# A change to a kernel

A Trainium2 kernel in Tile. Each change is traced through the code before it is run; then its result is given, and at the end why.

## The inputs

From the reference program:

~~~python
D_MODEL = 1024
BATCH = 1
SEQ = 512
DEPTH = 1
PLE_DIM = 256
D_FF = 2816
N_HEADS = 8
N_KV_HEADS = 2
HEAD_DIM = 64
HEADS_PER_GROUP = N_HEADS // N_KV_HEADS
NSA_WIDTH = N_HEADS * HEAD_DIM
KV_WIDTH = N_KV_HEADS * HEAD_DIM
S5_WIDTH = D_MODEL - NSA_WIDTH
S5_GROUP = 16
S5_GROUPS = S5_WIDTH // S5_GROUP
S5_STATE = 64
CMP_LEN = 32
CMP_STRIDE = 16
CMP_HIDDEN = 256
SEL_BLOCK = 64
SEL_TOPK = 16
WINDOW = 512
Q_BLOCK = 128
ROPE_THETA = 10000.0
RMS_EPS = 1e-6
NEG = -1e30
BIG = 1e9
IN_COLS = NSA_WIDTH + 6 * KV_WIDTH + 3 * N_HEADS + S5_WIDTH
kernel_name = "hybrid_nsa_s5_macaron_block"
~~~

The reference program's inputs, by name, type and shape:

~~~text
x: float32 [1, 512, 1024]
p: float32 [1, 1, 512, 256]
norm_ffn1: float32 [1, 1024]
ffn1_w1: float32 [1, 1024, 2816]
ffn1_w3: float32 [1, 1024, 2816]
ffn1_w2: float32 [1, 2816, 1024]
norm_mix: float32 [1, 1024]
w_in: float32 [1, 1024, 1816]
cmp_pe_k: float32 [1, 32, 64]
cmp_pe_v: float32 [1, 32, 64]
cmp_wk1: float32 [1, 2048, 256]
cmp_wk2: float32 [1, 256, 64]
cmp_wv1: float32 [1, 2048, 256]
cmp_wv2: float32 [1, 256, 64]
s5_a_re: float32 [1, 32, 64]
s5_a_im: float32 [1, 32, 64]
s5_log_dt: float32 [1, 32]
s5_b_re: float32 [1, 32, 64, 16]
s5_b_im: float32 [1, 32, 64, 16]
s5_c_re: float32 [1, 32, 16, 64]
s5_c_im: float32 [1, 32, 16, 64]
s5_d: float32 [1, 32, 16]
s5_w_glu: float32 [1, 512, 512]
s5_b_glu: float32 [1, 512]
w_out: float32 [1, 1024, 1024]
norm_ffn2: float32 [1, 1024]
ffn2_w1: float32 [1, 1024, 2816]
ffn2_w3: float32 [1, 1024, 2816]
ffn2_w2: float32 [1, 2816, 1024]
norm_ple: float32 [1, 1024]
w_ple_gate: float32 [1, 1024, 1024]
w_ple: float32 [1, 256, 1024]
norm_final: float32 [1024]
~~~

## The kernel

This version passes the check below. Parts that the changes do not touch are left out, as marked.

~~~python
import math
from contextlib import ExitStack, nullcontext
import numpy as np
import concourse.bass as bass
import concourse.tile as tile
from concourse import mybir
from concourse._compat import with_exitstack
F32 = mybir.dt.float32
FR = mybir.dt.float32r
BF = mybir.dt.bfloat16
I32 = mybir.dt.int32
AF = mybir.ActivationFunctionType
OP = mybir.AluOpType
AX = mybir.AxisListType
D_MODEL = 1024
SEQ = 512
PLE_DIM = 256
D_FF = 2816
KT = D_MODEL // 128
FT_N = D_FF // 128
CHUNKS = [range(0, 6), range(6, 12), range(12, 17), range(17, 22)]
UNIT = 1024
NEG = -1e30
MAGIC = 12582912.0
LOG2E = 1.4426950408889634
NG = 32
GC = 4
NCH = NG // GC
def _ffn_order():
    order = []
    for c, fl in enumerate(CHUNKS):
        order.append(("up", fl[0]))
        if c:
            order.append(("down", c - 1))
        order.extend(("up", f) for f in fl[1:])
    order.append(("down", len(CHUNKS) - 1))
    return order
FFN_ORDER = _ffn_order()
def _unit_widths():
    w = []
    def ffn():
        for kind, i in FFN_ORDER:
            w.extend([UNIT, UNIT] if kind == "up" else [UNIT] * len(CHUNKS[i]))
# ... lines 44 to 53 left out
UNIT_W = _unit_widths()
UNIT_OFF = np.concatenate([[0], np.cumsum(UNIT_W)]).tolist()
@with_exitstack
def block_kernel(ctx: ExitStack, tc: tile.TileContext, a: dict, out: bass.AP):
    nc = tc.nc
    V, S, G, PE = nc.vector, nc.scalar, nc.gpsimd, nc.tensor
    PS = bass.MemoryType.PSUM
    pers = ctx.enter_context(tc.tile_pool(name="pers", bufs=1, side="right"))
    ring = ctx.enter_context(tc.tile_pool(name="ring", bufs=1, side="right"))
    psum = ctx.enter_context(tc.tile_pool(name="psum", bufs=2, space=PS))
    dram = ctx.enter_context(tc.tile_pool(name="dram", bufs=1, space=bass.MemoryType.DRAM))
    def pad(pool, n):
        if n:
            pool.tile([128, n // 4], F32, name="pad", bufs=1)
    def bank(tag, shape=(128, 512), dt=F32):
        return psum.tile(list(shape), dt, tag=tag, name="ps_" + tag)
    h = pers.tile([128, KT, SEQ], F32, name="h")
    pad(pers, PADS[0])
    xv = a["xT"].rearrange("(k p) t -> p k t", p=128)
    gains = pers.tile([128, 4, KT], F32, name="gains")
    raws, loads = {}, {}
    def load_unit(i, q, parts=None):
        w = UNIT_W[i]
        raw = ring.tile([128, UNIT], F32, tag="raw", name="raw", bufs=4)
        src = a["wpack"][128 * UNIT_OFF[i]:128 * UNIT_OFF[i + 1]]
        raws[i] = raw
        if parts is None:
            loads[i] = q.dma_start(raw[:, :w], src.rearrange("(p c) -> p c", c=w))
            return None
        src = src.rearrange("(n p c) -> n p c", p=128, n=len(parts))
        return [lambda c=c, i=i: q.dma_start(raw[:, c], src[i]) for i, c in enumerate(parts)]
    PARTS = [slice(i * 256, i * 256 + 256) for i in range(UNIT // 256)]
# ... lines 86 to 95 left out
    ident = pers.tile([128, 128], F32, name="ident")
    nc.sync.dma_start(ident, a["ident"])
    identb = pers.tile([128, 128], BF, name="identb")
    G.tensor_copy(identb, ident)
    ones = pers.tile([128, 128], F32, name="ones")
    G.memset(ones, 1.0)
    pinned = tc.keep_in_program_order
    def mm(o, lhsT, rhs, start, stop, **kw):
        return PE.matmul(o, lhsT, rhs, start=start, stop=stop, **kw)
    unit_i = [0]
    wz = ring.tile([128, UNIT], FR, tag="hi", name="wz", bufs=3)[:, :SEQ // 2].bitcast(BF)
    V.memset(wz, 0.0)
    cold = bank("D")
    for i in range(COLD):
        pinned(mm(cold, wz[:, :128], wz, True, True))
    def unit(raw_only=False, keep=None, q=nc.scalar, after=None, at=None):
        i = unit_i[0] if at is None else at
        if at is None:
            unit_i[0] += 1
        w = UNIT_W[i]
        if i not in raws:
            load_unit(i, q)
        raw = raws.pop(i)
        if raw_only:
            return raw
        return split(raw, (slice(0, w),), keep, after)
    def free(i):
        return i
    def split_parts(raw, parts, keep=None, after=None, kept=free):
        pool, n = (keep, 5) if keep else (ring, 3)
        hi = pool.tile([128, UNIT], FR, tag="hi", name="hi", bufs=n)
        lo = pool.tile([128, UNIT], FR, tag="lo", name="lo", bufs=n)
        for c in parts:
            p, q = S.copy(hi[:, c], raw[:, c]), None
            with tc.issue_after(after.ins) if after else nullcontext():
                q = V.tensor_tensor(lo[:, c], raw[:, c], hi[:, c].bitcast(F32), OP.subtract)
            kept(p), kept(q)
            yield hi, lo
    def split(raw, parts=(slice(0, UNIT),), keep=None, after=None, kept=free):
        return list(split_parts(raw, parts, keep, after, kept))[-1]
    def mm3(o, wh, wl, xh, xl, first, last, kept=free):
        kept(mm(o, wh, xh, first, False))
        kept(mm(o, wh, xl, False, False))
        kept(mm(o, wl, xh, False, last))
    xpool = ctx.enter_context(tc.tile_pool(name="xpool", bufs=1))
    npool = ctx.enter_context(tc.tile_pool(name="npool", bufs=1, side="right"))
    class Norm:
        def __init__(self, gi, pool):
            self.gi = gi
            self.xh = pool.tile([128, KT, SEQ], FR, tag="xh", name="xh")
            self.xl = pool.tile([128, KT, SEQ], FR, tag="xl", name="xl")
            self.acc = npool.tile([128, SEQ], F32, tag="acc", name="acc", bufs=1)
        def split_k(self, k):
            g = gains[:, self.gi, k:k + 1]
            p = self.scaled = S.activation(self.xh[:, k, :], h[:, k, :], AF.Copy, scale=g)
            self.last = V.scalar_tensor_tensor(self.xl[:, k, :], h[:, k, :], g, self.xh[:, k, :].bitcast(F32),
                                               OP.mult, OP.subtract)
            return p, self.last
        def square(self, k, adder, tmp=None):
            if k == 0:
                return S.activation(self.acc, h[:, k, :], AF.Square)
            else:
                sq = tmp(k) if tmp else npool.tile([128, SEQ], F32, tag="sq", name="sq", bufs=1)
                S.activation(sq, h[:, k, :], AF.Square)
                adder.tensor_tensor(self.acc, self.acc, sq, OP.add)
        def feed(self, k):
            self.split_k(k)
            self.square(k, V)
        def quarter(self, r, c):
            return [[x[:, 4 * r + k, 256 * c:256 * c + 256] for x in (self.xh, self.xl)] for k in range(4)]
        def finish(self, pin=False):
            self.ri, pb = rsqrt_rows([self.acc], 4, pin)
            self.rb = npool.tile([128, SEQ], F32, tag="rb", name="rb", bufs=1)
            self.copied = V.tensor_copy(self.rb, pb)
    class Scaled(Norm):
        def __init__(self, gi, pool):
            self.gi = gi
            self.acc = npool.tile([128, SEQ], F32, tag="acc", name="acc", bufs=1)
        def feed(self, k):
            self.square(k, V)
        def spread(self, tmp, xpool, pool, pb):
            self.rb = pb
            self.xh, self.xl = (xpool.tile([128, KT, SEQ], FR, tag=n, name=n) for n in ("xh", "xl"))
            xs = [tmp() for _ in range(KT // 2)]
            def row(k):
                return xs[k // 2][:, k % 2]
            def scale(k):
                pinned(V.scalar_tensor_tensor(row(k), h[:, k, :], gains[:, self.gi, k:k + 1], pb, OP.mult, OP.mult))
                S.copy(self.xh[:, k], row(k))
# ... lines 185 to 190 left out
            def quarter(r, c, i):
                return xs[2 * r + i][:, :, 256 * c:256 * c + 256]
            def combine(n, a, b, op):
                t = tmp().rearrange("p a (b c) -> p (a b) c", c=256)
                with tc.issue_after(self.last.ins):
                    for i in range(2):
                        V.tensor_tensor(t[:, 2 * i:2 * i + 2], a(i), b(i), op)
                hi = pool.tile([128, 4, 256], FR, name=f"sh{n}")
                lo = pool.tile([128, 4, 256], FR, name=f"sl{n}")
                S.copy(hi, t)
                V.tensor_tensor(lo, t, hi.bitcast(F32), OP.subtract)
                return [(hi[:, k], lo[:, k]) for k in range(4)], lambda i: t[:, 2 * i:2 * i + 2]
# ... lines 203 to 208 left out
    def rsqrt_rows(parts, nb, pin=False, beside=None):
        steps = rsqrt_steps(parts, nb, pin, beside=beside)
        next(steps)
        return next(steps)
    def rsqrt_steps(parts, nb, pin=False, pin_last=False, beside=None):
        st = bank("D", (128, 4))[:, :nb] if isinstance(parts, list) else parts
# ... lines 215 to 219 left out
        ms, ri, t = (npool.tile([128, 4], F32, tag=n, name=n, bufs=2)[:, :nb] for n in ("ms", "ri", "nt"))
# ... lines 221 to 229 left out
        dg = npool.tile([128, 4, 128], F32, tag="dg", name="dg")[:, :nb]
# ... lines 231 to 242 left out
    def dump_h():
        for k in range(KT):
            nc.sync.dma_start(out.rearrange("(k p) t -> p k t", p=128)[:, k, :], h[:, k, :])
    negh = pers.tile([128, 4], F32, name="negh")
    G.memset(negh, -0.5)
    def ffn(nrm, done, pools, plain, bg=None, first=None):
        wait = next(bg) if bg else None
        fast = bg is None
        with ExitStack() as fctx:
            hp, fp, cp, xp = pools
            hid, ahead = {}, []
            def hidden(f, t3):
                hq = hp.tile([128, 2, SEQ], FR, tag="hq", name="hq")
                hh, hl = hq[:, 0], hq[:, 1]
                if fast or f >= plain:
                    S.copy(hh, t3)
                else:
                    V.tensor_copy(hh, t3)
                V.tensor_tensor(hl, t3, hh.bitcast(F32), OP.subtract)
                hid[f] = (hh, hl)
            def up_fast(f):
# ... lines 264 to 266 left out
                s13 = cp.tile([128, 2, 512], F32, tag="s13", name="s13", bufs=1)
# ... lines 268 to 270 left out
                aa = xp.tile([128, 2, 512], FR, tag="aa", name="aa")
# ... lines 272 to 275 left out
                s24 = cp.tile([128, 2, 512], F32, tag="s24", name="s24", bufs=1)
# ... lines 277 to 282 left out
                def product(o, w, half, x, first):
                    for k in range(4):
                        sl = slice(512 * half + k * 128, 512 * half + (k + 1) * 128)
                        for i, (a_, b_) in enumerate(((0, 0), (0, 1), (1, 0))):
                            mm(o, w[a_][:, sl], x[k][b_], first and k + i == 0, k == 3 and i == 2,
                               skip_group_check=True)
                def copied(n, o):
                    t = cp.tile([128, 256], F32, tag=n, name=n)
                    S.copy(t, o)
                    return t
# ... lines 293 to 296 left out
                def seventh():
                    product(zy[:, lo], u1, 0, nrm.t[2], True)
                    p[7] = copied("p7", zy[:, lo])
                def fifth():
                    product(zz[:, lo], u1, 1, nrm.t[0], False)
                    p[5] = copied("p5", zz[:, lo])
# ... lines 303 to 308 left out
                t1 = fp.tile([128, SEQ], F32, tag="t1", name="t1")
                t3 = fp.tile([128, SEQ], F32, tag="t3", name="t3")
                e = cp.tile([128, 256], F32, tag="e", name="e")
# ... lines 312 to 322 left out
            def paced(t3):
                if bg and wait is not None:
                    state["step"] = pace.tile([128, 1], F32, tag="step", name="step", bufs=3)
                    V.tensor_copy(state["step"], t3[:, 0:1])
            def renorm(k):
                row = k, k + KT // 2
                xs = [fp.tile([128, SEQ], F32, tag=n, name="xr") for n in ("t1", "t3")]
                raw = ring.tile([128, 2, SEQ], F32, tag="raw", name="xraw", bufs=4)
# ... lines 331 to 337 left out
                t = xp.tile([128, 4, 256], F32, tag="aa", name="xt")
                sums = [xp.tile([128, 4, 256], FR, name=f"{n}{k}") for n in ("sh", "sl")]
# ... lines 340 to 350 left out
                def part(f, j, w, k, i):
                    sl = slice(k * 128, (k + 1) * 128)
                    x_ = (nrm.xh, nrm.xl, nrm.xh)[i]
                    pinned(mm(z[f][j], w[i // 2][:, sl], x_[:, k, :], k + i == 0, k == KT - 1 and i == 2))
                def row(fs, k):
                    for f, j, w, n in ((0, 0, w00, 3), (0, 1, w01, 2), (1, 0, w10, 2)):
                        for i in range(n if f in fs else 0):
                            part(f, j, w, k, i)
# ... lines 359 to 369 left out
            def gate(f, z):
                t1 = fp.tile([128, SEQ], F32, tag="t1", name="t1")
                t3 = fp.tile([128, SEQ], F32, tag="t3", name="t3")
                S.activation(t1, z[0], AF.Silu)
                V.tensor_tensor(t3, t1, z[1], OP.mult)
                hidden(f, t3)
                paced(t3)
            def up(f):
# ... lines 378 to 390 left out
                if f == 0:
                    ahead.append(split(unit(True), kept=pinned))
                    p = pinned(nrm.square(0, V))
                    with tc.issue_after(p.ins):
                        for k in range(1, KT):
                            nrm.square(k, V, lambda k: fp.tile([128, SEQ], F32, tag=("t1", "t3")[k % 2], name="sq"))
# ... lines 397 to 401 left out
                t1 = fp.tile([128, SEQ], F32, tag="t1", name="t1")
                t3 = fp.tile([128, SEQ], F32, tag="t3", name="t3")
# ... lines 404 to 433 left out
            for kind, i in FFN_ORDER:
                if kind == "up":
                    up(i)
                    for _ in range(4):
                        if wait is not None and i >= wait:
                            wait = next(bg, None)
                else:
                    if bg and i == 1:
                        xp, cp = xp(fctx)
                    down(CHUNKS[i], i == len(CHUNKS) - 1, renorm if bg and i == 1 else None)
    s5i = dram.tile([128, NG, 256], F32, tag="s5i", name="s5i")
    fd, cd, sd = (s5i[:, :, i:j] for i, j in ((0, 128), (128, 192), (192, 256)))
    s5o = dram.tile([128, NG, 256], F32, tag="s5o", name="s5o")
    md, gd = (s5o[:, :, i:j] for i, j in ((0, 128), (128, 256)))
    r8 = pers.tile([128, NG], F32, name="r8")
    def s5_constants(sp, late_pool):
        yield 3
        if True:
            def paced(by=None):
                seen = late_pool.tile([128, 1], F32, tag="seen", name="seen")
                return tc.issue_after(G.tensor_copy(seen, state["step"] if by is None else by).ins)
            def t32(name, n=1):
                return sp.tile([128, n, NG], F32, name=name) if n > 1 else sp.tile([128, NG], F32, name=name)
            def late(dst, src):
                with tc.issue_after(loads[7].ins):
                    nc.scalar.dma_start(dst, src)
            prm = t32("prm", 3)
            late(prm, a["s5_prm"])
            bx = sp.tile([128, 2, NG, 16], F32, tag="bx", name="bx")
            late(bx, a["s5_b"])
            cx = sp.tile([128, 2, NG, 16], F32, name="cx")
            late(cx, a["s5_c"])
            dk = sp.tile([16, NG], F32, name="dk")
            late(dk, a["s5_dT"])
            sgn = late_pool.tile([128, 2], F32, name="sgn")
# ... lines 469 to 471 left out
            def exp(dst, src, w):
                xc, kk, f, p = (sp.tile([128, w], F32, tag=f"ex{i}", name=f"ex{i}") for i in range(4))
                ii = sp.tile([128, w], I32, tag="exi", name="exi")
# ... lines 475 to 486 left out
            PI = (3.140625, 9.67502593994140625e-4, 1.50995798977e-7)
            def reduce_pi(x, k, ph, mult):
                V.tensor_scalar(k, ph, 1.0 / (mult * math.pi), MAGIC, OP.mult, OP.add)
                V.tensor_scalar(k, k, -MAGIC, None, OP.add)
                src = ph
                for c in PI:
                    V.scalar_tensor_tensor(x, k, -c * mult, src, OP.mult, OP.add)
                    src = x
# ... lines 495 to 505 left out
            J = 9
            ph, px, kk, z = t32("ph", J), t32("px", J), t32("pk", J), t32("pz", J)
            sn, cs = (late_pool.tile([128, J, NG], F32, name=n) for n in ("sn", "cs"))
# ... lines 509 to 566 left out
            dd = sp.tile([16, NG, 16], F32, name="dd")
            V.tensor_tensor(dd, ident[:16, None, :16].to_broadcast([16, NG, 16]),
                            dk[:, :, None].to_broadcast([16, NG, 16]), OP.mult)
            b2 = sp.tile([128, 2, NG, 16], F32, name="b2")
            bt = sp.tile([128, NG, 16], F32, tag="bt", name="bt")
            def bc(t):
                return t[:, :, None].to_broadcast([128, NG, 16])
# ... lines 574 to 582 left out
            zz = late_pool.tile([128, 1, 112], F32, tag="zz", name="zz")
# ... lines 584 to 588 left out
            ft = sp.tile([128, NG, 8, 16], F32, tag="big0", name="ft")
# ... lines 590 to 599 left out
            fs = late_pool.tile([128, NG, 128], F32, tag="big1", name="fs")
# ... lines 601 to 606 left out
            gt = sp.tile([128, NG, 9, 16], F32, tag="big0", name="gt")
            cp = sp.tile([128, NG, 16], F32, name="cp")
            ct = sp.tile([128, NG, 16], F32, tag="bt", name="ct")
# ... lines 610 to 622 left out
            kt = late_pool.tile([16, NG, 128], F32, tag="big1", name="kt")
# ... lines 624 to 637 left out
            tcs = late_pool.tile([128, 2, NG, 64], F32, tag="big1", name="tcs")
            tc_, ts_ = tcs[:, 0], tcs[:, 1]
            w1 = late_pool.tile([128, NG, 32], F32, tag="bx", name="w1")
# ... lines 641 to 664 left out
    pace = ctx.enter_context(tc.tile_pool(name="pace", bufs=1, side="right"))
    def feed_next(gi, pool=xpool, kind=Norm):
        def done(m):
            if m == 0:
                state["n"] = kind(gi, pool)
            state["n"].feed(m)
        return done
# ... lines 672 to 681 left out
    with ExitStack() as f1:
        hp1 = f1.enter_context(tc.tile_pool(name="hid", bufs=7, reuse_waits="tile"))
        pad(pace, PADS[4])
        fp1 = f1.enter_context(tc.tile_pool(name="ffn", bufs=2, side="right", reuse_waits="tile"))
        s5d = f1.enter_context(tc.tile_pool(name="s5d", bufs=1, side="right", reuse_waits="tile"))
        s5c = ExitStack()
        sp = s5c.enter_context(tc.tile_pool(name="s5c", bufs=1, side="right", reuse_waits="tile"))
        def combos(fctx):
            s5c.close()
            n1.t = [], [], [], []
            pool = fctx.enter_context(tc.tile_pool(name="sums", bufs=1, reuse_waits="tile"))
            pad(pool, XSHIFT)
            beside = fctx.enter_context(tc.tile_pool(name="combos", bufs=1, reuse_waits="tile"))
            pad(beside, 512 - XSHIFT)
            return pool, beside
# ... lines 697 to 704 left out
    ud = dram.tile([512, 8, 64], F32, tag="ud", name="ud")
    qd = dram.tile([2, 128, 2, SEQ], F32, tag="qd", name="qd")
    kd = dram.tile([128, 2, SEQ], F32, tag="kd", name="kd")
    kcd = dram.tile([64, 2, SEQ], F32, tag="kcd", name="kcd")
    vcd = dram.tile([2, 64, SEQ], F32, tag="vcd", name="vcd")
    def mixer(ctx):
        mp = ctx.enter_context(tc.tile_pool(name="mix", bufs=1, reuse_waits="tile"))
        KA = mp.tile([128, 4, SEQ], FR, name="KA")
        KB = mp.tile([128, 4, SEQ], FR, name="KB")
        VL = mp.tile([128, 4, 4, 128], FR, name="VL")
        VLc = mp.tile([128, 2, 128], FR, name="VLc")
        KAc = mp.tile([128, 192], FR, name="KAc")
        ind = mp.tile([128, 128], FR, name="ind")
        pad(mp, 128)
        gp1 = mp.tile([128, 4, 24], F32, name="gp1")
        maskq = mp.tile([128, 128], BF, name="maskq")
        maskk = mp.tile([128, 128], BF, name="maskk")
        cmq = mp.tile([128, 4, 32], BF, name="cmq")
        for dst, n in ((maskq, "maskq"), (maskk, "maskk"), (cmq, "cmaskq"), (ind[64:128], "ind")):
            G.dma_start(dst, a[n])
        sel = mp.tile([48, 8], F32, name="sel")
        nc.scalar.dma_start(sel, a["sel"])
        orow = mp.tile([48, 3], F32, name="orow")
        nc.scalar.dma_start(orow, a["orow"])
        pe = mp.tile([128, 2, 16], F32, name="pe")
        nc.scalar.dma_start(pe, a["pe"])
        w2 = mp.tile([128, 2, 2, 64], F32, name="w2")
        nc.scalar.dma_start(w2, a["cmp_w2"])
        bglu = mp.tile([128, 4], F32, name="bglu")
        nc.scalar.dma_start(bglu, a["b_glu"])
        zero = mp.tile([128, 1], F32, name="zero")
        pad(mp, PADS[1])
        G.memset(zero, 0.0)
        tp = ctx.enter_context(tc.tile_pool(name="tmp", bufs=1, reuse_waits="tile"))
        s5x = ExitStack()
        s5w = s5x.enter_context(tc.tile_pool(name="s5w", bufs=2, reuse_waits="tile"))
        def fills():
            for br in range(2):
                V.tensor_copy(KB[64:112, 2 * br:2 * br + 2, :],
                              orow[:, br + 1:br + 2, None].to_broadcast([48, 2, SEQ]))
            V.tensor_scalar(bglu, bglu, 0.5, None, OP.mult)
            V.tensor_copy(VLc.rearrange("p g d -> p (g d)"), zero[:, 0:1].to_broadcast([128, 256]))
            V.tensor_copy(KAc, zero[:, 0:1].to_broadcast([128, 192]))
        at = {}
# ... lines 749 to 752 left out
        def proj(name, tag="A", beside=None):
            wu = unit(at=next(at[name]))
            o = bank(tag)
            for k in range(KT):
                sl = slice(k * 128, (k + 1) * 128)
                for j, (w_, x_) in enumerate(((0, nm.xh), (0, nm.xl), (1, nm.xh))):
                    p = mm(o, wu[w_][:, sl], x_[:, k, :], k + j == 0, k == KT - 1 and j == 2)
                    if beside is not None:
                        pinned(p)
                if beside and k in beside:
                    beside[k]()
            return o
        table = []
        def act(*args, **kw):
            with tc.issue_after(table[0].ins):
                S.activation(*args, **kw)
        def gelu2(o, x, w, tag):
            t = tp.tile([128, SEQ], F32, tag=tag, name="gt")[:, :w]
            act(t, x, AF.Square)
            V.scalar_tensor_tensor(t, t, 1 / 0.044715, x, OP.add, OP.mult)
            act(t, t, AF.Tanh, scale=math.sqrt(2 / math.pi) * 0.044715)
            V.scalar_tensor_tensor(o, t, 1.0, x, OP.add, OP.mult)
        def s5_input():
            norm = rsqrt_steps([nm.acc], 4, True, True)
            out = []
            def spread():
                nm.ri, pb = next(norm)
                nm.rb = npool.tile([128, SEQ], F32, tag="rb", name="rb", bufs=1)
                c = V.tensor_copy(nm.rb, pb)
                for t, raw in zip((cosr, sinr), ropes):
                    V.tensor_tensor(t, raw, nm.rb, OP.mult)
                with tc.issue_after(c.ins):
                    fills()
            sides = {SUMS_U: lambda: next(norm)}, {CAST_U: spread}, {}, None
            for m in range(4):
                out.append(proj("u", TU[m % 2], sides[m]))
                for i in (() if m == 0 else (0, 1) if m == 1 else (m,)):
                    ut = mp.tile([128, 8, 64], F32, tag="ut", name="ut", bufs=2)
# ... lines 791 to 799 left out
        turn = mp.tile([128, 2, SEQ], F32, tag="turn", name="turn")
        cosr, sinr = turn[:, 0], turn[:, 1]
        ropes = []
        for i in range(2):
            raw = tp.tile([128, SEQ], F32, tag=f"r{i + 1}", name="rope")
            nc.gpsimd.dma_start(raw, a["rope"][:, i])
            ropes.append(raw)
        u8 = s5w.tile([128, NG, 64], F32, tag="u8", name="u8", bufs=1)
        zs = [s5w.tile([128, 2, GC, 64], F32, name="z", bufs=1, tag=f"z{i}") for i in range(2)]
        for z in zs:
            G.memset(z[:, :, :, 0:1], 0.0)
        def s5_in(j):
            si_ = s5w.tile([128, GC, 256], F32, tag="si", name="si", bufs=3)
            G.dma_start(si_, s5i[:, GC * j:GC * j + GC])
            so = s5w.tile([128, GC, 384], F32, tag="so", name="so")
# ... lines 815 to 819 left out
            t1, t2 = (s5w.tile([128, GC, 64], F32, tag=n, name=n, bufs=1) for n in ("t1", "t2"))
# ... lines 821 to 824 left out
            vv = s5w.tile([128, GC, 64], F32, tag="vv", name="vv", bufs=1)
# ... lines 826 to 832 left out
        def swapped(so, after):
            with tc.issue_after(after.ins):
                for r in (0, 64):
                    S.copy(so[64 - r:128 - r, :, 256:384], so[r:r + 64, :, 128:256])
        def s5_out(j, yc, so, z):
            y = bank(TY, (128, GC // 2, 128))
            for i in range(GC // 2):
                for n, lhs in enumerate((u8[:, GC * j:GC * j + GC], z[:, 0], z[:, 1])):
                    for p in range(2):
                        g = 2 * i + p
                        mm(y[64 * p:64 * p + 64, i], lhs[:, g], so[:, g, 128 * n:128 * n + 128], n == 0, n == 2)
            for p in range(2):
                dst = yc[:, :, 64 * (j % 2):64 * (j % 2) + 64].rearrange("c t (i p o) -> p c i t o", p=2, o=16)[p]
                last = S.copy(dst, y[64 * p:64 * p + 64].rearrange("c i (t o) -> c i t o", o=16))
            return last
        def s5_back(m, yc):
            p = bank(TP, (128, 64, 8))
            for t in range(8):
                PE.transpose(p[:, :, t], yc[:, t], ident[:64, :64])
            if m < 2:
                yt = mp.tile([128, SEQ], F32, tag="ut", name="yt", bufs=2)
            else:
                yt = npool.tile([128, SEQ], F32, tag=("sq", "dg")[m - 2], name="yt", bufs=1)
            S.copy(yt, p.rearrange("p c t -> p (c t)"))
            yts.append(yt)
        yts = []
        def s5_all():
# ... lines 860 to 862 left out
            for j in range(NCH):
                nxt = s5_in(j + 1) if j + 1 < NCH else None
                yield
                if j % 2 == 0:
                    ysb = s5w.tile([64, 8, 128], F32, tag="ysb", name="ysb", bufs=1)
# ... lines 868 to 874 left out
        def rotary(name, dst, tag):
            oa = proj(name, tag)
            yield
            ob = proj(name, tag)
            a1, b1, a2, b2 = (tp.tile([128, SEQ], F32, tag=n, name=n) for n in ("r1", "rb1", "r2", "r3"))
            V.tensor_tensor(a1, oa, cosr, OP.mult)
            V.tensor_tensor(a2, oa, sinr, OP.mult)
            V.tensor_tensor(b1, ob, sinr, OP.mult)
            V.tensor_tensor(b2, ob, cosr, OP.mult)
            V.tensor_tensor(a1, a1, b1, OP.subtract)
            V.tensor_tensor(a2, a2, b2, OP.add)
            nc.sync.dma_start(dst[:, 0], a1)
            nc.sync.dma_start(dst[:, 1], a2)
            yield
        def keys():
            yield from rotary("k", kd, "A")
            for b in range(4):
                kf = mp.tile([128, SEQ], F32, tag="ra", name="kf", bufs=2)
                src = kd[32 * b:32 * b + 32].rearrange("r a t -> (r a) t")
                nc.sync.dma_start(kf[0:64], src)
                nc.sync.dma_start(kf[64:128], src)
                S.copy(KA[:, b], kf)
                V.tensor_tensor(KB[0:64, b], kf[0:64], KA[0:64, b].bitcast(F32), OP.subtract)
                if b % 2:
                    yield
        def cmp_kv():
            o = proj("kc")
            ta = mp.tile([128, SEQ], F32, tag="ra", name="ra", bufs=2)
            tb = tp.tile([128, SEQ], F32, tag="rb1", name="rb1")
            V.tensor_tensor(ta, o, cosr, OP.mult)
            V.tensor_tensor(tb[0:64], o[64:128], sinr[64:128], OP.mult)
            V.tensor_tensor(tb[64:128], o[0:64], sinr[0:64], OP.mult)
            V.tensor_tensor(ta[0:64], ta[0:64], tb[0:64], OP.subtract)
            V.tensor_tensor(ta[64:128], ta[64:128], tb[64:128], OP.add)
            for half in range(2):
                nc.sync.dma_start(kcd[:, half], ta[64 * half:64 * half + 64])
            yield
            o = proj("vc")
            ta = mp.tile([128, SEQ], F32, tag="ra", name="ra", bufs=2)
            V.tensor_tensor(ta, o, nm.rb, OP.mult)
            nc.sync.dma_start(vcd.rearrange("g d t -> (g d) t"), ta)
            yield
        def v_gates():
            wv = [unit(at=i) for i in at["v"]]
            for b in range(4):
                o = bank("A")
# ... lines 921 to 937 left out
        def windows(src, i, dst):
            ev = []
            for g in range(2):
                st = tp.tile([128, SEQ], F32, tag=f"r{g + 1}", name="cst")
# ... lines 942 to 952 left out
        def cmp_all():
            kt = [tp.tile([128, SEQ], F32, tag=n, name="cs") for n in ("rb1", "r3")]
# ... lines 955 to 957 left out
            for l in range(16):
# ... lines 959 to 961 left out
                for i in range(2):
                    xs = sps[i][lo][:, l % 8].rearrange("p g j -> p (g j)")[:, lo:64]
                    w = (2 * i + l % 2) * 256
                    mm(ps[64 * i:64 * i + n], xs, raw[:, w:w + 256], l == 0, l == 15)
                if l % 2:
                    yield
            KBc = state["KBc"] = mp.tile([128, 4, 2, 128], FR, tag="turn", name="KBc")
            G.dma_start(KBc.rearrange("p q g j -> p (q g j)"), a["kbc"])
            ht = tp.tile([128, SEQ], F32, tag="r3", name="ht")[:, :256]
            gelu2(ht, ps, 256, "rb1")
# ... lines 972 to 974 left out
            hid = npool.tile([128, SEQ], F32, tag="acc", name="chid", bufs=1)[:, :256].rearrange("p (m c) -> p m c", m=2)
            S.activation(hid, pt, AF.Copy, scale=0.5)
            hk, hv = hid[:, :, 0:63], hid[:, :, 64:127]
            p = bank("D", (64, 2, 32))
            for m in range(2):
                mm(p.rearrange("p g j -> p (g j)")[:, 0:63], w2[:, 0, m], hk[:, m], m == 0, m == 1)
            p = p[:, :, 0:31]
            kah = KAc[:, 0:128].rearrange("p (g i j) -> p g i j", g=2, i=2)
            S.copy(kah[0:64, :, 0, 0:31], p)
            S.copy(kah[64:128, :, 0, 0:31], p)
            V.tensor_tensor(kah[0:64, :, 1, 0:31], p, kah[0:64, :, 0, 0:31].bitcast(F32), OP.subtract)
            for g in range(2):
                V.tensor_copy(KBc[0:64, :, g, 0:31],
                              kah[0:64, g:g + 1, 1, 0:31].bitcast(F32).to_broadcast([64, 4, 31]))
            for g in range(2):
                p = bank("D", (31, 64))
                for m in range(2):
                    mm(p, hv[:, m, 32 * g:32 * g + 31], w2[:, 1, m], m == 0, m == 1)
                S.copy(VLc[0:31, g, 0:64], p)
                V.tensor_tensor(VLc[0:31, g, 64:128], p, VLc[0:31, g, 0:64].bitcast(F32), OP.subtract)
        def glu():
            for m in range(4):
                yt = yts[m]
                gelu2(yt, yt, SEQ, GT[m % 2])
                yield
            for m in range(4):
                if m % 2 == 0:
                    raw = unit(True, at=next(at["glu"]))
                o = bank("A")
                for k in range(4):
                    q = (m * 4 + k) % 8
                    mm(o, raw[:, q * 128:(q + 1) * 128], yts[k], k == 0, k == 3)
                sg = mp.tile([128, SEQ], F32, tag="ra", name="sg", bufs=2)
                act(sg, o, AF.Tanh, scale=0.25, bias=bglu[:, m:m + 1])
                V.scalar_tensor_tensor(sg, sg, 1.0, yts[m], OP.add, OP.mult)
                S.activation(oh[:, 4 + m], sg, AF.Copy, scale=0.25)
                V.scalar_tensor_tensor(ol[:, 4 + m], sg, 0.25, oh[:, 4 + m].bitcast(F32), OP.mult, OP.subtract)
                yield
        def out_half(ks, done=None, tags="A"):
            n = len(ks)
            for m in range(KT):
                o = bank(tags[m % len(tags)])
                behind = "first" in state and not done
                for j, k in enumerate(ks):
                    q = (m * n + j) % 8
                    if q == 0:
                        raw = unit(True)
                        with tc.issue_after(state["oh"]) if done and m == 4 else nullcontext():
                            wu = split(raw, after=state["ol"] if done and m == 4 else None)
                    sl = slice(q * 128, (q + 1) * 128)
                    with tc.issue_after(state["score" if j < n // 2 else "first"]) if behind else nullcontext():
                        mm3(o, wu[0][:, sl], wu[1][:, sl], oh[:, k], ol[:, k], j == 0, j == n - 1)
                with tc.issue_after(state["ol"].ins) if behind else nullcontext():
                    V.tensor_tensor(h[:, m], h[:, m], o, OP.add)
# ... lines 1029 to 1032 left out
        nmax = mp.tile([128, 4, 3, 8], F32, name="nmax")
        den = mp.tile([128, 4, 3, 8], F32, name="den")
        def queries(qb, pool):
            tq = slice(qb * 128, (qb + 1) * 128)
            QA = pool.tile([128, 8, 128], FR, tag="QA", name="QA", bufs=2)
            QB = pool.tile([128, 8, 128], FR, tag="QB", name="QB", bufs=2)
            envs[qb].update(QA=QA, QB=QB)
            if qb > 1:
                S.copy(QB[64:128], ind[64:128, None, :].bitcast(F32).to_broadcast([64, 8, 128]))
            else:
                G.dma_start(QB[64:128], ind[64:128, None, :].to_broadcast([64, 8, 128]))
            for i, (hs, st) in enumerate(zip((slice(0, 4), slice(4, 8)), STAGE[qb])):
                src = qd[i].rearrange("(h r) a t -> (r a) h t", h=4)[:, :, tq]
                if st == "ra":
                    qf = mp.tile([128, 4, 128], F32, tag=st, name="qf", bufs=2)
                else:
                    qf = tp.tile([128, 4, 128], F32, tag=st, name="qf")
                nc.sync.dma_start(qf[0:64], src)
                nc.sync.dma_start(qf[64:128], src)
                S.activation(QA[:, hs], qf, AF.Copy, scale=0.125)
                S.activation(QB[0:64, hs], qf[0:64], AF.Copy, scale=0.125)
                V.scalar_tensor_tensor(QA[64:128, hs], qf[64:128], 0.125, QA[64:128, hs].bitcast(F32),
                                       OP.mult, OP.subtract)
                yield
        def scores(qb, tags="B"):
            nk = (qb + 1) * 128
            QA, QB = envs[qb]["QA"], envs[qb]["QB"]
            nb = 2 if qb == 0 else 1
            n = 4 // (qb + 1) // nb
            KAg, KBg = (t.rearrange("p (r g) t -> p g r t", g=2) for t in (KA, KB))
            for j, (h0, b0) in enumerate((h0, b0) for half in range(2) for b0 in range(0, 2, nb)
                                         for h0 in range(4 * half, 4 * half + 4, n)):
                s_ = bank(tags[j % len(tags)])[:, :n * nb * nk].rearrange("p (h r k) -> p h r k", h=n, r=nb)
                for i in range(n):
                    g, rs = (h0 + i) // 4, slice(b0, b0 + nb)
                    mm(s_[:, i], QA[:, h0 + i], KAg[:, g, rs, :nk], i == 0, False)
                    mm(s_[:, i], QB[0:112, h0 + i], KBg[0:112, g, rs, :nk], False, False)
                mm(s_[:, :, :, nk - 128:], identb, maskq[:, None, None, :].to_broadcast([128, n, nb, 128]), False, True)
                mc, dc = (t[:, qb, 1 + b0:1 + b0 + nb, h0:h0 + n].rearrange("p r h -> p h r") for t in (nmax, den))
                V.tensor_reduce(mc, s_, AX.X, OP.max, negate=True)
                for i in range(n):
                    for r in range(nb):
                        act(s_[:, i, r], s_[:, i, r], AF.Exp, bias=mc[:, i, r:r + 1], accum_out=dc[:, i, r:r + 1])
                yield
        def compressed(*qbs):
            for qb in qbs:
                QA, QB = envs[qb]["QA"], envs[qb]["QB"]
# ... lines 1080 to 1085 left out
                ec = ap_.tile([128, 8, 32], F32, tag="ec", name="ec", bufs=1)
# ... lines 1087 to 1095 left out
        def shifts(q0, q1):
            n = 24 * (q1 - q0)
            cc = tp.tile([128, SEQ], FR, tag="rb1", name="cc")[:, :24 * 4].rearrange("p (q a c) -> p q a c", q=2, a=2)
            ccs.update({q0 + i: cc[:, i] for i in range(q1 - q0)})
            flat = "p q b h -> p (q b h)"
            t = tp.tile([128, SEQ], F32, tag="r3", name="lw")
# ... lines 1102 to 1121 left out
            V.tensor_tensor(cc[:, :, 1], b, cc[:, :, 0].bitcast(F32), OP.subtract)
        def shift_rows(qb):
            ct = bank(CT, (48, 128))
            PE.transpose(ct, ccs[qb].rearrange("p a b -> p (a b)").bitcast(F32), ident)
            V.tensor_tensor(envs[qb]["QB"][64:112], ct[:, None, :].to_broadcast([48, 8, 128]),
                            sel[:, :, None].to_broadcast([48, 8, 128]), OP.mult)
        def values(qb, env):
            tq = slice(qb * 128, (qb + 1) * 128)
            QA, QB = env["QA"], env["QB"]
            for g in range(2):
# ... lines 1132 to 1136 left out
                for i, (br, kb) in enumerate(blocks):
# ... lines 1138 to 1151 left out
                    e = ap_.tile([128, 512], F32, tag="e", name="e", bufs=3)
                    eh = ap_.tile([128, 512], FR, tag="eh", name="eh", bufs=4)
# ... lines 1154 to 1158 left out
                    el = ap_.tile([128, 512], FR, tag="el", name="el", bufs=4)
# ... lines 1160 to 1166 left out
                t = ap_.tile([64, 2, 2, 128], F32, tag="pt", name="pt", bufs=1)
                S.copy(t.rearrange("p a b q -> p (a b q)"), po[64:128])
                o2 = ap_.tile([128, 2, 128], F32, tag="o2", name="o2")
# ... lines 1170 to 1175 left out
        oh = xpool.tile([128, KT, SEQ], FR, tag="xh", name="oh")
        ol = xpool.tile([128, KT, SEQ], FR, tag="xl", name="ol")
# ... lines 1178 to 1183 left out
        for step in PLAN.split():
            if step == "close":
                s5x.close()
                ap_ = ctx.enter_context(tc.tile_pool(name="att", bufs=2, reuse_waits="tile"))
# ... lines 1188 to 1201 left out
    x2pool = x2.enter_context(tc.tile_pool(name="xpool2", bufs=1, reuse_waits="tile"))
    pad(x2pool, XSHIFT)
    x2pad = x2.enter_context(tc.tile_pool(name="xpad2", bufs=1))
    pad(x2pad, 512 - XSHIFT)
    hp2 = x2.enter_context(tc.tile_pool(name="hid2", bufs=7, reuse_waits="tile"))
    fp2 = x2.enter_context(tc.tile_pool(name="ffn2", bufs=2, reuse_waits="tile"))
    pp = fp2.tile([128, 2, 512], F32, tag="s13", name="pp", bufs=1)
    nc.sync.dma_start(pp, a["pT"].rearrange("(k p) t -> p k t", p=128))
    ph = fp2.tile([128, 2, 512], FR, tag="s24", name="ph", bufs=1)
    pl = x2pool.tile([128, 2, 512], FR, tag="aa", name="pl")
# ... lines 1212 to 1222 left out
    pled = dram.tile([D_MODEL, SEQ], F32, tag="pled", name="pled")
    norm2 = rsqrt_steps([n2.acc], 4, True, True)
    for m in range(KT):
# ... lines 1226 to 1228 left out
        for k in range(2):
# ... lines 1230 to 1235 left out
            if (m, k) == NORM_AT[1]:
                _, pb2 = next(norm2)
                n2.spread(lambda: hp2.tile([128, 2, SEQ], F32, tag="hq", name="xn"), xpool, x2pool, pb2)
        et = fp2.tile([128, SEQ], F32, tag=("t1", "t3")[m % 2], name="et")
# ... lines 1240 to 1244 left out
    with tc.tile_pool(name="gate", bufs=2, reuse_waits="tile") as gp:
        pad(gp, PADS[2])
        gf = gp.tile([128, KT], F32, tag="gf", name="gf", bufs=1)
        gp.tile([128, PADS[3] // 4], F32, name="gpad", bufs=1)
        ple = gp.tile([128, KT, SEQ], F32, tag="ple", name="ple", bufs=1)
# ... lines 1250 to 1252 left out
        acc = npool.tile([128, SEQ], F32, tag="acc", name="accf", bufs=1)
        hg = gp.tile([128, POOLED, SEQ], F32, tag="hg", name="hg", bufs=1)
        inv = gp.tile([128, SEQ // 2], F32, tag="inv", name="inv", bufs=1)
        wz = gp.tile([128, SEQ], BF, tag="wz", name="wz", bufs=1)
        G.memset(wz, 0.0)
        ov = out.rearrange("(k p) t -> p k t", p=128)
        def products(i, wu, cs, kept=free, beside={}):
            o = bank("AB"[i % 2])[:, :cs.stop - cs.start]
            for k in range(KT):
                sl = slice(k * 128, (k + 1) * 128)
                for j, (w_, x_) in enumerate(((0, ng.xh), (0, ng.xl), (1, ng.xh))):
                    kept(mm(o, wu[w_][:, sl], x_[:, k, cs], k + j == 0, k == KT - 1 and j == 2))
                if k in beside:
                    beside[k]()
            return o
        def gated(i, o, cs, kept=free, beside={}):
            n = cs.stop - cs.start
            t = gp.tile([128, SEQ], F32, tag="gt", name="gt")[:, :n]
# ... lines 1271 to 1279 left out
            sq = gp.tile([128, SEQ], F32, tag="gsq", name="gsq")[:, :n]
# ... lines 1281 to 1286 left out
        def final(m, cs, pb, kept=free):
            kept(V.scalar_tensor_tensor(ple[:, m, cs], h[:, m, cs], gf[:, m:m + 1], pb, OP.mult, OP.mult))
        def gained(m, cs):
            S.activation(hg[:, m, cs], h[:, m, cs], AF.Copy, scale=gf[:, m:m + 1])
        def final_pool(m, cs, pb):
            G.tensor_tensor(ple[:, m, cs], hg[:, m, cs], pb, OP.mult)
        def store(m, cs, q):
            q.dma_start(ov[:, m:m + 2, cs], ple[:, m:m + 2, cs])
# ... lines 1295 to 1301 left out
        for i, wu in wl.items():
# ... lines 1303 to 1306 left out
        def ends(n):
            def emit():
                for m in [m for _, m in zip(range(n), rest)]:
                    final(m, c0, got[0], pinned)
            return emit
# ... lines 1312 to 1315 left out
        st = bank("D", (128, 4))[:, :2]
        def sums(t, first):
            for b in range(2):
                pinned(mm(st[:, b:b + 1], t[:, b * 128:(b + 1) * 128], ones[:, 0:1], first and not b,
                          not first and b == 1, skip_group_check=True))
        def warm(n):
            o = bank("C")
            for _ in range(n):
                pinned(mm(o, wz[:, :128], wz, True, True))
# ... lines 1325 to 1337 left out
        for m in range(POOLED, KT):
            final(m, c1, pb, pinned)
        store(2, c1, nc.sync)
        store(4, c1, nc.sync)
        store(0, c1, nc.scalar)
        store(6, c1, nc.sync)
POOLED = 2
COLD = 10
WARM = 9, 6
SUMS, CAST = 3, 2
SUMS_U, CAST_U = 7, 5
E = 2, 1, 3
PLAIN = 14, 2
RENORM = 12
NORM_AT = (2, 0), (4, 1)
XSHIFT = 224
CT = "D"
VT = "CB", "CB", "C", "C"
TU, TQ, TW, TY, TP = "AD", "AA", "C", "D", "D"
TS = "AB", "AB", "BC", "BBBBBBBBBCBCBCBC"
GT = "r1", "r2"
STAGE = ("ra", "ra"), ("ra", "ra"), ("ra", "ra"), ("ra", "ra")
PLAN = """u u u k s s u k k q s q s Q p3 s s s k s Q s t3 t3 s t3 z t3 s s t3 s p3 s z t3 t3 s s t3 t3 s g t3 g t3 g t3
v t3 c v v c t3 v c c p2 t2 t3 t3 t2 p2 c c c t2 c c t2 t2 c v t2 t2 t2 t2 t2 t2 t2 t2 t2 g close p1 p1 p0 x3
p0 g t2 g t2 g g t1 t1 x2 f S2 t1 f t1 t1 f t1 t1 f f t0 t0 R2 f x1 t0 R3 V3 V3 V3 V3 V3 V3 V3 V3 V3 V3 V3 V3
V3 V3 V3 V3 x0 f V3 t1 V3 V3 V2 V2 V2 V2 V2 t0 V2 V2 V2 V2 V2 S0 V2 R1 R0 V2 V2 V2 V2 V1 V1 V1 V1 V1 V1 V1
V1 V1 V1 V1 V0 V0 V0 V0 V0 V0 V0 f"""
DEBUG_STOP = None
PADS = 320, 0, 224, 24832, 60
def _pack_weights(x):
    f32 = np.float32
    units = []
    def add(arr):
        units.append(np.ascontiguousarray(arr, dtype=f32).reshape(-1))
    def up_tile(w, f):
        add(w[:, f * 128:(f + 1) * 128].reshape(KT, 128, 128).transpose(1, 0, 2))
    def m_major(w, ms, ks):
        tiles = [w[k * 128:(k + 1) * 128, m * 128:(m + 1) * 128] for m in ms for k in ks]
        for i in range(0, len(tiles), 8):
            add(np.concatenate(tiles[i:i + 8], axis=1))
    def half_tiles(w, v, f):
        for ws, hs in (((w, v), (0, 1)), ((v, w), (0, 1))):
            add(np.concatenate([t[512 * hf:512 * hf + 512, f * 128:(f + 1) * 128].reshape(4, 128, 128)
                                .transpose(1, 0, 2) for t, hf in zip(ws, hs)], axis=1))
    def ffn(w1, w3, w2, plain=FT_N):
        for kind, i in FFN_ORDER:
            if kind == "up" and i >= plain:
                half_tiles(w1, w3, i)
            elif kind == "up":
                up_tile(w1, i)
                up_tile(w3, i)
            else:
                m_major(w2, range(KT), CHUNKS[i])
# ... lines 1391 to 1426 left out
def _pairs(v, axis):
    return np.take(v, np.arange(64).reshape(2, 32).T.reshape(-1), axis=axis)
def _rope_tables():
    inv = np.float32(10000.0) ** (-np.arange(32, dtype=np.float32) / np.float32(32))
    ang = np.arange(SEQ, dtype=np.float32)[None, :] * inv.astype(np.float32)[:, None]
    t = np.stack([np.cos(ang.astype(np.float64)), np.sin(ang.astype(np.float64))], axis=1).astype(np.float32)
    return np.tile(t, (4, 1, 1))
# ... lines 1434 to 1456 left out
    def dup(v):
        return np.concatenate([v, v], axis=0)
# ... lines 1459 to 1462 left out
    def pair(r, i):
        return c(np.stack([np.concatenate([r, i], axis=0), np.concatenate([i, r], axis=0)], axis=1))
# ... lines 1465 to 1495 left out
def kernel(**inputs):
    import concourse.bacc as bacc
    from concourse.bass_utils import run_bass_kernel_spmd
    arrays = prep(inputs)
    nc = bacc.Bacc("TRN2", target_bir_lowering=False, num_devices=1)
    aps = {n: nc.dram_tensor("in_" + n, v.shape, mybir.dt.from_np(v.dtype), kind="ExternalInput").ap()
           for n, v in arrays.items()}
    out = nc.dram_tensor("out_0", (D_MODEL, SEQ), F32, kind="ExternalOutput").ap()
    with tile.TileContext(nc, schedule_with_timeline_sim=True) as tc:
        block_kernel(tc, aps, out)
    r = run_bass_kernel_spmd(nc, [{"in_" + n: v for n, v in arrays.items()}], core_ids=[0])
    return np.ascontiguousarray(r.results[0]["out_0"].T)[None]
~~~

## The check

Each version is built for the chip and then run in the instruction-level simulator with its race detector on. The run must end, and the outputs must be finite and agree with the reference within bounds. A version can fail by a data race, a semaphore race, a deadlock, NaN or inf, wrong values, a read of memory that it has not written, or a refusal by the build. The simulator fills memory that was never written with NaN and refuses most reads of bytes that still belong to an earlier tile. Tile gives a tile its slot at its first write; tiles of one tag take their slots in the order in which the code first writes them, while other ready work may be reordered; a deadlock over slots is found when the kernel is built.

## Change 1, to the kernel above

~~~diff
--- before.py
+++ after.py
@@ -888,15 +888,18 @@
             yield
         def keys():
             yield from rotary("k", kd, "A")
-            for b in range(4):
+            for b0 in (0, 2):
                 kf = mp.tile([128, SEQ], F32, tag="ra", name="kf", bufs=2)
-                src = kd[32 * b:32 * b + 32].rearrange("r a t -> (r a) t")
-                nc.sync.dma_start(kf[0:64], src)
-                nc.sync.dma_start(kf[64:128], src)
-                S.copy(KA[:, b], kf)
-                V.tensor_tensor(KB[0:64, b], kf[0:64], KA[0:64, b].bitcast(F32), OP.subtract)
-                if b % 2:
-                    yield
+                halves = slice(0, 64), slice(64, 128)
+                for i, r in enumerate(halves):
+                    b = b0 + i
+                    nc.sync.dma_start(kf[r], kd[32 * b:32 * b + 32].rearrange("r a t -> (r a) t"))
+                for i, r in enumerate(halves):
+                    b = b0 + i
+                    S.copy(KA[r, b], kf[r])
+                    S.copy(KA[halves[1 - i], b], kf[r])
+                    V.tensor_tensor(KB[0:64, b], kf[r], KA[r, b].bitcast(F32), OP.subtract)
+                yield
         def cmp_kv():
             o = proj("kc")
             ta = mp.tile([128, SEQ], F32, tag="ra", name="ra", bufs=2)
@@ -982,10 +985,10 @@
             kah = KAc[:, 0:128].rearrange("p (g i j) -> p g i j", g=2, i=2)
             S.copy(kah[0:64, :, 0, 0:31], p)
             S.copy(kah[64:128, :, 0, 0:31], p)
-            V.tensor_tensor(kah[0:64, :, 1, 0:31], p, kah[0:64, :, 0, 0:31].bitcast(F32), OP.subtract)
             for g in range(2):
-                V.tensor_copy(KBc[0:64, :, g, 0:31],
-                              kah[0:64, g:g + 1, 1, 0:31].bitcast(F32).to_broadcast([64, 4, 31]))
+                low = kah[64 * g:64 * g + 64, g, 1, 0:31]
+                V.tensor_tensor(low, p[:, g], kah[0:64, g, 0, 0:31].bitcast(F32), OP.subtract)
+                V.tensor_copy(KBc[0:64, :, g, 0:31], low[:, None, :].bitcast(F32).to_broadcast([64, 4, 31]))
             for g in range(2):
                 p = bank("D", (31, 64))
                 for m in range(2):
@@ -997,13 +1000,21 @@
                 yt = yts[m]
                 gelu2(yt, yt, SEQ, GT[m % 2])
                 yield
+            ys = []
+            for yt in yts:
+                yh, yl = (ap_.tile([128, SEQ], FR, tag=n, name="y", bufs=4) for n in ("eh", "el"))
+                S.copy(yh, yt)
+                V.tensor_tensor(yl, yt, yh.bitcast(F32), OP.subtract)
+                ys.append((yh, yl))
+            yield
             for m in range(4):
                 if m % 2 == 0:
-                    raw = unit(True, at=next(at["glu"]))
+                    wu = unit(at=next(at["glu"]))
                 o = bank("A")
                 for k in range(4):
                     q = (m * 4 + k) % 8
-                    mm(o, raw[:, q * 128:(q + 1) * 128], yts[k], k == 0, k == 3)
+                    sl = slice(q * 128, (q + 1) * 128)
+                    mm3(o, wu[0][:, sl], wu[1][:, sl], *ys[k], k == 0, k == 3)
                 sg = mp.tile([128, SEQ], F32, tag="ra", name="sg", bufs=2)
                 act(sg, o, AF.Tanh, scale=0.25, bias=bglu[:, m:m + 1])
                 V.scalar_tensor_tensor(sg, sg, 1.0, yts[m], OP.add, OP.mult)
@@ -1041,17 +1052,20 @@
                 S.copy(QB[64:128], ind[64:128, None, :].bitcast(F32).to_broadcast([64, 8, 128]))
             else:
                 G.dma_start(QB[64:128], ind[64:128, None, :].to_broadcast([64, 8, 128]))
-            for i, (hs, st) in enumerate(zip((slice(0, 4), slice(4, 8)), STAGE[qb])):
-                src = qd[i].rearrange("(h r) a t -> (r a) h t", h=4)[:, :, tq]
-                if st == "ra":
-                    qf = mp.tile([128, 4, 128], F32, tag=st, name="qf", bufs=2)
-                else:
-                    qf = tp.tile([128, 4, 128], F32, tag=st, name="qf")
-                nc.sync.dma_start(qf[0:64], src)
-                nc.sync.dma_start(qf[64:128], src)
-                S.activation(QA[:, hs], qf, AF.Copy, scale=0.125)
-                S.activation(QB[0:64, hs], qf[0:64], AF.Copy, scale=0.125)
-                V.scalar_tensor_tensor(QA[64:128, hs], qf[64:128], 0.125, QA[64:128, hs].bitcast(F32),
+            qf = mp.tile([128, 4, 128], F32, tag="ra", name="qf", bufs=2)
+            halves = slice(0, 64), slice(64, 128)
+            def load(i):
+                nc.sync.dma_start(qf[halves[i]], qd[i].rearrange("(h r) a t -> (r a) h t", h=4)[:, :, tq])
+            load(0)
+            if qb < 3:
+                load(1)
+            for i, r in enumerate(halves):
+                if i and qb == 3:
+                    load(1)
+                hs = slice(4 * i, 4 * i + 4)
+                S.activation(QA[r, hs], qf[r], AF.Copy, scale=0.125)
+                S.activation(QB[0:64, hs], qf[r], AF.Copy, scale=0.125)
+                V.scalar_tensor_tensor(QA[halves[1 - i], hs], qf[r], 0.125, QA[r, hs].bitcast(F32),
                                        OP.mult, OP.subtract)
                 yield
         def scores(qb, tags="B"):
@@ -1356,9 +1370,8 @@
 TU, TQ, TW, TY, TP = "AD", "AA", "C", "D", "D"
 TS = "AB", "AB", "BC", "BBBBBBBBBCBCBCBC"
 GT = "r1", "r2"
-STAGE = ("ra", "ra"), ("ra", "ra"), ("ra", "ra"), ("ra", "ra")
 PLAN = """u u u k s s u k k q s q s Q p3 s s s k s Q s t3 t3 s t3 z t3 s s t3 s p3 s z t3 t3 s s t3 t3 s g t3 g t3 g t3
-v t3 c v v c t3 v c c p2 t2 t3 t3 t2 p2 c c c t2 c c t2 t2 c v t2 t2 t2 t2 t2 t2 t2 t2 t2 g close p1 p1 p0 x3
+v t3 c v v c t3 v c c p2 t2 t3 t3 t2 p2 c c c t2 c c t2 t2 c v t2 t2 t2 t2 t2 t2 t2 t2 t2 g close p1 g p1 p0 x3
 p0 g t2 g t2 g g t1 t1 x2 f S2 t1 f t1 t1 f t1 t1 f f t0 t0 R2 f x1 t0 R3 V3 V3 V3 V3 V3 V3 V3 V3 V3 V3 V3 V3
 V3 V3 V3 V3 x0 f V3 t1 V3 V3 V2 V2 V2 V2 V2 t0 V2 V2 V2 V2 V2 S0 V2 R1 R0 V2 V2 V2 V2 V1 V1 V1 V1 V1 V1 V1
 V1 V1 V1 V1 V0 V0 V0 V0 V0 V0 V0 f"""
~~~

### Trace

1. The hunks, in order.
 - `keys()`: one `kf` (mp, tag "ra", bufs=2) now serves blocks b0 and b0+1, one per partition half. It writes KA[:, b] in two ScalarE copies and KB[0:64, b] in one VectorE subtract.
 - `cmp_all`: the low part of group g moves to partitions 64g..64g+63 of KAc, columns (g, i=1, 0:31), and KBc[0:64] is filled from it.
 - `glu()`: eight tiles from `ap_` (tags "eh" and "el", bufs=4), one more yield, split weights from `unit(at=...)`, and `mm3` in place of `mm`.
 - `queries()`: one `qf` for both head halves, with hi and lo of heads 4..7 swapped in QA. `STAGE` is gone.
 - PLAN: one more `g` between the two `p1` steps.

2. Keys, by hand. At b0=0, kf[0:64] takes kd rows 0..31 and kf[64:128] takes rows 32..63. Each is (32·2)=64 partitions by 512.
 - i=0: KA[0:64,0] and KA[64:128,0] both come from kf[0:64]. KB[0:64,0] = kf[0:64] − KA[0:64,0].
 - i=1: r is 64:128. KA[64:128,1] and KA[0:64,1] both come from kf[64:128]. KB[0:64,1] = kf[64:128] − KA[64:128,1].
 - b0=2 does the same for blocks 2 and 3.

 The old code duplicated one block over both halves, so KA and KB hold the same values as before. Is the partition shift a hazard on VectorE? The Trainium skill's VectorE page makes a hang depend on two SBUF inputs starting in different quadrants. Here both start at 64, or both at 0, and only the output differs.

3. Yields of `keys()`: two from rotary, then one per b0, so four. Before, they came at b=1 and b=3, also four. PLAN's first line has `k`, `k k` and a later `k`, which is four.

4. Queries, i=0. QA[0:64, 0:4] = 0.125·qf[0:64] rounded. QB[0:64, 0:4] is the same. QA[64:128, 0:4] = 0.125·qf[0:64] − QA[0:64, 0:4], so hi is low and lo is high, as before.
 i=1: QA[64:128, 4:8] = hi from qf[64:128], QB[0:64, 4:8] = hi, and QA[0:64, 4:8] = lo. All 128 partitions of each head half are written within one step. The two SBUF inputs of the subtract share a start partition in both trips.
 Does the swap hurt `scores`? `mm(s_[:, i], QA[:, h0 + i], KAg...)` contracts 128 rows against KA, whose halves are equal by step 2, giving (hi+lo)·kh either way. `QB[0:112]` against `KBg[0:112]` needs hi in rows 0..63, and that holds.

5. Could a score step read heads 4..7 before the second half is made? For qb=3, n=1, so the first 8 score steps use heads 0..3. PLAN between the two `p3` has five `t3`. For qb=2, two `t2` stand between the two `p2`. The `t1` and `t0` steps follow both of their `p` steps. No early read.

6. Does a load of qd precede its write? For qb=3, load(0) reads qd[0] at the first `p3`, after both `q` steps. `if i and qb == 3: load(1)` runs at the second `p3`, after the second `Q`. The tokens read "Q p3 s s s k s Q ... p3". For qb<3 both loads come at the first step, and `p2`, `p1` and `p0` all come after both `Q`. Taking `q` and `Q` as the two rotary generators, each load finds written DRAM, and Tile orders the DMA behind the writer.

7. The qf of qb=3 now lives across a yield in tag "ra" with two slots. First writes in code order are kf(b0=0), qf3, kf(b0=2), then the cmp_kv tile `ta` (if `z` is that generator), with the second `p3` after that. kf(0) is finished by its own copies, so kf(2) gets a slot. `ta` gets kf(2)'s slot once that is read.
 Even if `ta` had to wait for qf3, what remains of qf3 is load(1) and its three operations. They need qd[1], from `Q` steps earlier in the code, and nothing from `ta`. No cycle is visible. For qb 2, 1 and 0 no "ra" tile is first written between the two steps. The `g` inside the p1 pair takes only "eh" and "el".

8. KAc. The tile is zeroed by `fills()` over all 192 columns. kh goes to both halves for i=0.
 - g=0: low = p[:,0] − kah[0:64,0,0] at partitions 0..63, as before.
 - g=1: low sits at partitions 64..127, and partitions 0..63 of those columns stay zero.

 With QA's heads 4..7 holding hi at 64..127, the i=1 columns give hi·kl, and the zero half meets lo. With the old QA layout this would be lo·kl, so the two edits need each other and both are present.
 Operands: one PSUM input `p[:, g]` and one SBUF input starting at 0, with output at 64. That is one PSUM tensor input, which VectorE may take. `low[:, None, :].bitcast(F32)` is [64,1,31] broadcast to [64,4,31], matching KBc[0:64,:,g,0:31]. KBc thus still holds kl in rows 0..63, opposite QB's hi.

9. The lines of `compressed` and `values` that contract KAc are left out. A contraction of QA over all 128 rows agrees with step 8. One of QB rows with the i=1 columns would not, but nothing printed shows it.

10. `glu` yields: four gelu, one split, four output steps, so nine. PLAN's `g` count: three on line one, one before `close`, one between the `p1` steps, then "g t2 g t2 g g" for four. Total nine. `ap_` is bound at `close`, after the fourth `g` and before the fifth, which is the first to call `ap_.tile`. The closure name is bound in time.

11. Slots of "eh" and "el": four y pairs fill bufs=4 exactly. Size is 512·4 bytes, the same as the `values` tiles, so the pool does not grow. Their last readers are the matmuls of the ninth `g`, before the first `V3`. The tile of `compressed` shown is "ec"; its other lines are left out. `ap_` overlays `s5w`, but the sources `yts` live in mp and npool, so the split does not read reused bytes.

12. Weights: `unit(at=...)` splits into ring "hi"/"lo", bufs=3. One pair lives over m=0,1 and the next over m=2,3. The steps in between are `t2` scores, which call no `unit`. Columns reach q=7, that is 1024, and the passing code reads raw to the same column. `mm3(o, wu[0], wu[1], *ys[k], k == 0, k == 3)` binds xh, xl, first and last. start is set only on the first of 12 matmuls and stop on the twelfth. All operands are FR, written by S.copy and VectorE. The value is wh·yh + wh·yl + wl·yh, so only the lo·lo term is dropped.

13. `STAGE` has no other use in the printed lines.

14. Weighing: no fault has been found. The riskiest new access is group 1's low part at partitions 64..127 of KAc. It is closed by `S.activation(QA[r, hs], qf[r], ...)` with r=64:128 for heads 4..7, together with the zeroing in `fills()`. What is left is the unseen contraction in `compressed` and `values`, plus slot pressure on "ra", "eh" and "el". The forecast is that it passes.

Verdict before the run: it passes the check (chance of passing: 84 in 100).

### Result

The version passed the check.

## Why change 1 passed

A near version produced NaN or inf:

~~~text
NonfiniteError: qd_3593 has 32768 nan elements, 100%
~~~

From that version to this one:

~~~diff
--- before.py
+++ after.py
@@ -1055,7 +1055,12 @@
             qf = mp.tile([128, 4, 128], F32, tag="ra", name="qf", bufs=2)
             halves = slice(0, 64), slice(64, 128)
+            def load(i):
+                nc.sync.dma_start(qf[halves[i]], qd[i].rearrange("(h r) a t -> (r a) h t", h=4)[:, :, tq])
+            load(0)
+            if qb < 3:
+                load(1)
             for i, r in enumerate(halves):
-                nc.sync.dma_start(qf[r], qd[i].rearrange("(h r) a t -> (r a) h t", h=4)[:, :, tq])
-            for i, r in enumerate(halves):
+                if i and qb == 3:
+                    load(1)
                 hs = slice(4 * i, 4 * i + 4)
                 S.activation(QA[r, hs], qf[r], AF.Copy, scale=0.125)
~~~

The easiest place to break was the first `p3` step. PLAN reads "q s q s Q p3 s s s k s Q", so that step stands between the two `Q` steps. `rotary` stores its result only in its second step, by `nc.sync.dma_start(dst[:, 0], a1)` and the line after it. Taking the tokens as the generators' steps, `qd[0]` is written by then and `qd[1]` is not.

The near version loaded both halves at the first step for every qb. The message says "qd_3593 has 32768 nan elements, 100%". One slice of `qd[1]` over `tq` is 128·2·128 = 32768 elements, so the whole read was unwritten. The message does not name the reading line; `qf[64:128]` from `qd[1]` at qb=3 is the likely one.

The passing version guards the early load with `if qb < 3:` and issues it under `if i and qb == 3:`, at the second `p3`, which stands after the second `Q`. For qb 2, 1 and 0 the first step already follows both `Q` steps. The deciding rule is that a reader placed in the code before the writer gets no dependency on it. It follows from the code order together with the message's NaN fill of unwritten memory. What the near version would read on a chip is not run.

The trace in hindsight. Step 6 decided it: `qd[1]` is loaded at the second `p3`, after the second `Q`. The recounts hold: five `t3` between the `p3` steps, eight score steps on heads 0..3, nine `g`, 12 matmuls per output. Step 14 calls group 1's low part the riskiest access, yet the near run shows that the early load was the place that broke. Step 6 took `q` and `Q` as the rotary generators and step 7 took `z` as `cmp_kv`; the dispatch is left out. Step 7's statement about "ra" between the two `p0` steps also rests on `x3`, whose lines are partly left out. For the simulator the pass settles the doubts on `compressed` and `values` and on slots for "ra", "eh" and "el".

To carry over. When loads of several halves are hoisted together in interleaved generators, check for each block that the step issuing each load stands after the step that stores that half to DRAM.
